# A change to a kernel

A Trainium2 kernel in raw Bass. Each change is traced through the code before it is run; then its result is given, and at the end why.

## The inputs

From the reference program:

~~~python
D_MODEL = 1024
BATCH = 1
SEQ = 256
DEPTH = 1
DEC_BATCH = 8
DEC_SEQ = 8
PAST_LEN = 2048
PAGE_SIZE = 128
DN_HEADS = 8
DN_DK = 128
DN_DV = 128
DN_CONV = 4
DN_CHUNK = 64
GM_WIDTH = 1024
GM_GROUPS = 8
GM_CHUNK = 128
N_EXPERTS = 32
TOP_K = 4
D_EXPERT = 1024
SWIGLU_LIMIT = 7.0
SWIGLU_ALPHA = 1.702
MOE_BLOCK = 128
PLE_DIM = 256
EPS = 1e-6
QK_W = DN_HEADS * DN_DK
V_W = DN_HEADS * DN_DV
QKV_W = 2 * QK_W + V_W
IN_SIZES = (QKV_W, DN_HEADS, DN_HEADS, V_W, GM_WIDTH, GM_WIDTH, D_MODEL, D_MODEL)
IN_COLS = sum(IN_SIZES)
kernel_name = 'hybrid_gdn_chunkmlp_moe_step'
~~~

The reference program's inputs, by name, type and shape:

~~~text
x_prompt: float32 [1, 256, 1024]
x_sample: float32 [8, 8, 1024]
state_delta: float32 [1, 8, 8, 128, 128]
state_conv: float32 [1, 8, 3, 3072]
p_prompt: float32 [1, 1, 256, 256]
p_sample: float32 [1, 8, 8, 256]
norm1_g: float32 [1, 1024]
w_in: float32 [1, 1024, 8208]
conv_w: float32 [1, 4, 3072]
a_log: float32 [1, 8]
dt_bias: float32 [1, 8]
dn_norm_g: float32 [1, 128]
w_proj_a: float32 [1, 1024, 1024]
gm_ln_g: float32 [1, 1024]
gm_ln_b: float32 [1, 1024]
gm_ws: float32 [1, 8, 128, 128]
gm_bs: float32 [1, 8, 128]
w_proj_b: float32 [1, 1024, 1024]
w_out: float32 [1, 1024, 1024]
norm2_g: float32 [1, 1024]
router_w: float32 [1, 1024, 32]
router_b: float32 [1, 32]
moe_w1: float32 [1, 32, 1024, 2048]
moe_b1: float32 [1, 32, 2048]
moe_w2: float32 [1, 32, 1024, 1024]
moe_b2: float32 [1, 32, 1024]
norm3_g: float32 [1, 1024]
ple_w: float32 [1, 256, 1024]
ple_gate_w: float32 [1, 1024, 1024]
final_norm_g: float32 [1024]
~~~

## The kernel

This version passes the check below. Parts that the changes do not touch are left out, as marked.

~~~python
from contextlib import ExitStack
import numpy as np
import concourse.bass as bass
from concourse import mybir
F32 = mybir.dt.float32
BF16 = mybir.dt.bfloat16
I32 = mybir.dt.int32
U32 = mybir.dt.uint32
ALU = mybir.AluOpType
ACT = mybir.ActivationFunctionType
AX = mybir.AxisListType
P = 128
D = 1024
KD = D // P
SEQ, DB, DS = 256, 8, 8
TOK = SEQ + DB * DS
TILES = ((0, 128), (128, 128), (256, 64))
H = 8
QKV = 3 * D
FT = QKV // P
TAPS = 4
G = 8
NE, TOPK = 32, 4
SLOTS = 64
MAXB = NE + TOK * TOPK // SLOTS
PLE = 256
EPS = 1e-6
LIMIT, ALPHA = 7.0, 1.702
COL_AB, COL_GATE, COL_U, COL_V, COL_MA, COL_MB = 3072, 3088, 4112, 5136, 6160, 7184
LEVELS = (7, 7, 3)
FAR = 16384.0
CONST = {}
def _constants():
    i = np.arange(P)
    row, col = i[:, None], i[None, :]
    same8 = (row // DS == col // DS)
    parts = [("ident", row == col), ("ones", np.ones((P, P))),
             ("tri", col >= row), ("tri8", (col >= row) & same8), ("same8", same8),
             ("before", row < col)]
    for lev in range(7):
        n = 1 << lev
        parts.append((f"level{lev}", (row // (2 * n) == col // (2 * n)) & ((row // n) % 2 == 0) & ((col // n) % 2 == 1)))
    parts += [("seq8", row // DS == i[None, :DB]),
              ("slot", np.broadcast_to(i[None, :] % SLOTS, (P, P))),
              ("block", np.broadcast_to(i[None, :SLOTS], (P, SLOTS))),
              ("expert", np.broadcast_to(i[None, :NE], (P, NE))),
# ... lines 47 to 49 left out
    at, out = 0, []
# ... lines 51 to 55 left out
CONSTS = _constants()
NCONST = CONSTS.shape[1]
def hybrid_layer(nc, t):
    ctx = ExitStack()
    with ctx:
        sems = {}
        def sem(name):
            if name not in sems:
                sems[name] = ctx.enter_context(nc.semaphore(name))
            return sems[name]
        arena_words = 53000
        arena = ctx.enter_context(nc.sbuf_tensor("arena", [P, arena_words], F32))
        top = [0]
        def region(words):
            at = top[0]
            top[0] += words
            assert top[0] <= arena_words, top[0]
            return at
        def view(at, *dims):
            n = int(np.prod(dims))
            v = arena[:, at:at + n]
            if len(dims) == 1:
                return v
            names = "abcd"[:len(dims)]
            return v.rearrange(f"p ({' '.join(names)}) -> p {' '.join(names)}",
                               **{k: d for k, d in zip(names, dims)})
        UNIT = 4096
        slot_at = [region(UNIT) for _ in range(6)]
        FRONT_SLOTS = 2
# ... lines 85 to 94 left out
        def cst(name, rows=P, cols=None):
            at, n = CONST[name]
            return arena[0:rows, cst_at + at:cst_at + at + (n if cols is None else cols)]
        ident = cst("ident")
# ... lines 99 to 101 left out
        qkvT = view(qkv_at, FT, TOK)
        gateT = view(gate_at, KD, TOK)
        uT = view(u_at, KD, TOK)
        vtok = view(slot_at[2], 3, D)
        oT = view(qkv_at, H, TOK)
        maT = view(slot_at[2] + 3 * D, H, TOK)
        mbT = view(slot_at[2] + 3 * D + H * TOK, H, TOK)
        rs = view(slot_at[2], 2 * H, TOK)
        ZW = 3 + SEQ + DB * (3 + DS)
        CW = ZW - 3
# ... lines 112 to 121 left out
        def heads(at):
            return view(at, H, P)
        DBm, AT, mT, X, XT, W, rT, r = [heads(scratch + i * 1024) for i in range(8)]
        Al = [DBm, r]
        qd, kd, qS = [heads(x_at + i * 1024) for i in range(3)]
        GR, S, S0x = [heads(big_at + i * 1024) for i in range(3)]
        S0 = [view(v_at + i * 1024, DB, P) for i in range(3)] + [view(big_at + 2048, DB, P)]
        sgm = view(scratch, KD, TOK)
# ... lines 130 to 132 left out
        WT = view(scratch + 5120, G, P)
        WT8 = view(scratch + 6144, G, 64)
# ... lines 135 to 139 left out
        sm = [small_at]
        def small(*dims):
            n = int(np.prod(dims))
            v = view(sm[0], *dims) if len(dims) > 1 else arena[:, sm[0]:sm[0] + n]
            sm[0] += n
            assert sm[0] <= small_at + 1100
            return v
# ... lines 147 to 156 left out
        gce = small(3, 16)
        dcol = small(3, 8)
        gend = small(3, 8)
        tA = small(3, 8)
        tB = small(3, 8)
        msum = small(3)
        mvar = small(3)
        mrs = small(3)
        g_conv = colsT[:, 0:FT * TAPS].rearrange("p (t f) -> p t f", f=FT)
        g1, g2, g3 = (colsT[:, 96 + 8 * i:104 + 8 * i] for i in range(3))
        dng = colsT[:, 120:121]
        mo = [hT_at]
        uslot3 = 5
        def moe(*dims):
            n = int(np.prod(dims))
            v = view(mo[0], *dims) if len(dims) > 1 else arena[:, mo[0]:mo[0] + n]
            mo[0] += n
            assert mo[0] <= small_at
            return v
# ... lines 176 to 216 left out
        ps = ctx.enter_context(nc.psum_tensor("ps", [P, 8, 512], F32))
        pj = [ps[:, 0, :], ps[:, 1, :]]
        def pair(b, n=P):
            return ps[:, b:b + 2, :].rearrange("p a (h c) -> p (a h) c", c=P)[:, :, 0:n]
        G01, G23, G45 = (lambda n=P: pair(2, n)), (lambda n=P: pair(4, n)), (lambda n=P: pair(6, n))
# ... lines 222 to 228 left out
        NCH = len(chunk_src)
        C_GATE, C_U, C_V, C_MA, C_MB, C_PA, C_PB, C_WO = 6, 8, 10, 12, 14, 16, 18, 20
        landed = [sem(f"weights_landed{s}") for s in range(6)]
        used = [sem(f"weights_used{s}") for s in range(6)]
        N_QKV, N_AB, N_GATE, N_U, N_V, N_MA, N_MB, N_YA, N_YB, N_WO, N_END = (
            0, 24, 25, 33, 41, 47, 55, 63, 71, 79, 85)
        free_at = [4 * (c + 1) for c in range(6)]
        for n0, per in ((N_GATE, 4), (N_U, 4), (N_V, 3), (N_MA, 4), (N_MB, 4), (N_YA, 4), (N_YB, 4), (N_WO, 3)):
# ... lines 237 to 239 left out
        def bank_wait(pe, n):
            if n >= 2:
                pe.wait_ge(bank_free[n % 2], n // 2)
        def evacuated(eng, n):
            eng.wait_ge(bank_free[n % 2], n // 2 + 1)
        def chunk_wait(eng, c):
            eng.wait_ge(landed[c % FRONT_SLOTS], 16 * (c // FRONT_SLOTS + 1))
        before = [len([c for c in range(NCH) if c % FRONT_SLOTS == s]) for s in range(6)]
        uslot = [(u + 2) % 6 for u in range(6)]
        class Chain:
            def __init__(self, eng, s):
                self.eng, self.s, self.n = eng, s, 0
            def __call__(self, ins):
                self.n += 1
                ins.then_inc(self.s, 1)
            def wait(self):
                self.eng.wait_ge(self.s, self.n)
            def link(self, ins):
                self(ins)
                self.wait()
# ... lines 260 to 277 left out
            def chunk(c):
                sp.wait_ge(proj_done, free_at[c - FRONT_SLOTS])
                sp.dma_start(slots[c % FRONT_SLOTS], chunk_src[c]).then_inc(landed[c % FRONT_SLOTS], 16)
# ... lines 281 to 285 left out
                sp.wait_ge(sem("S0_new"), h + 1)
                sp.dma_start(t["out_sd_s"][0, :, h].rearrange("b k v -> k b v"), S0[h % 4]).then_inc(sem(f"S0_stored{h % 4}"), 16)
            chunk(C_PA + 1)
            sp.wait_ge(sem("o_normed"), 3)
# ... lines 290 to 311 left out
            def unit_src(e, u):
                if u < 4:
                    return t["moe_w1"][0, e, u * 256:(u + 1) * 256, :].rearrange("(k p) n -> p k n", p=P)
                return t["moe_w2"][0, e, (u - 4) * 512:(u - 3) * 512, :].rearrange("(k p) n -> p k n", p=P)
            def unit_dst(u):
                return slots[uslot[u]].rearrange("p k n -> p (k n)").rearrange("p (k n) -> p k n", k=2 if u < 4 else 4)
# ... lines 318 to 359 left out
            def fill_old(n):
                if n >= 3:
                    pool.wait_ge(sem("conv_done"), n - 2)
                    pool.wait_ge(sem("last3_done"), 2 * (n - 2))
                pool.wait_ge(sem("old_turned"), n // 4 + 1)
                zs = zpad[n % 3][:, 3 + SEQ:].rearrange("p (b j) -> p b j", b=DB)
                pool.tensor_copy(zs[:, :, 0:3], oldT[:, n, :].rearrange("p (b j) -> p b j", b=DB)).then_inc(sem("old_filled"), 1)
            def keep_last(n):
                evacuated(pool, n)
                zs = zpad[n % 3][:, 3 + SEQ:].rearrange("p (b j) -> p b j", b=DB)
                pool.tensor_copy(last3[:, n, 0:3], zpad[n % 3][:, SEQ:SEQ + 3]).then_inc(sem("last3_done"), 1)
                pool.tensor_copy(last3[:, n, 3:27].rearrange("p (b j) -> p b j", b=DB), zs[:, :, DS:DS + 3]).then_inc(sem("last3_done"), 1)
# ... lines 372 to 382 left out
            def load_state(i):
                pool.dma_start(S0[i % 4], t["state_delta"][0, :, i % H].rearrange("b k v -> k b v")).then_inc(sem(f"S0_in{i % 4}"), 16)
# ... lines 385 to 395 left out
                    pool.wait_ge(sem("kS_done"), 1)
# ... lines 397 to 411 left out
                pool.wait_ge(sem("kS_head"), i - 3)
# ... lines 413 to 417 left out
                pool.wait_ge(sem("u_ready"), 3)
# ... lines 419 to 423 left out
            pool.wait_ge(sem("o_normed"), 3)
# ... lines 425 to 440 left out
        def _(pe):
            def mm(out, lhsT, rhs, first, last):
                return pe.matmul(out, lhsT, rhs, start=first, stop=last, skip_group_check=True)
# ... lines 444 to 459 left out
            def features(n, c, m, rhs):
                chunk_wait(pe, c)
                bank_wait(pe, n)
                for k in range(KD):
                    last = mm(pj[n % 2][:, 0:TOK], slots[c % FRONT_SLOTS][:, k, m * P:(m + 1) * P], rhs[:, k, :], k == 0, k == KD - 1)
                last.then_inc(proj_done, 1)
            def rows(n, c, tt, lhs):
                t0, tn = TILES[tt]
                chunk_wait(pe, c)
                bank_wait(pe, n)
                for k in range(KD):
                    last = mm(pj[n % 2][0:tn, :], lhs[:, k, t0:t0 + tn], slots[c % FRONT_SLOTS][:, k, :], k == 0, k == KD - 1)
                last.then_inc(proj_done, 1)
# ... lines 473 to 496 left out
            def fill(count=1):
                for _ in range(count):
                    n = filled[0]
                    filled[0] += 1
                    if n < N_V:
                        features(n, C_GATE + (n - N_GATE) // 4, (n - N_GATE) % 4, hT)
                    elif n < N_MA:
                        rows(n, C_V + (n - N_V) // 3, (n - N_V) % 3, hT)
                    else:
                        features(n, C_MA + (n - N_MA) // 4, (n - N_MA) % 4, hT)
# ... lines 507 to 515 left out
            for tt, (t0, tn) in enumerate(TILES):
# ... lines 517 to 568 left out
                if tt == 1:
                    for h in range(H):
                        mm(G01(tn)[:, h, :], S[:, h, :], qkvT[:, H + h, t0:t0 + tn], True, True)
                        m = mm(G23(tn)[:, h, :], S[:, h, :], qd[:, h, 0:tn], True, True)
                    m.then_inc(sem("kS_done"), 1)
                if tt == 2:
                    for h in range(H):
                        pe.wait_ge(sem(f"S0_in{h % 4}"), 16 * (h // 4 + 1))
                        for b in range(DB):
                            c0 = t0 + DS * b
                            mm(G01()[:, h, DS * b:DS * b + DS], S0[h % 4][:, b, :], qkvT[:, H + h, c0:c0 + DS], True, True)
                            m = mm(G23()[:, h, DS * b:DS * b + DS], S0[h % 4][:, b, :], qd[:, h, DS * b:DS * b + DS], True, True)
                        m.then_inc(sem("kS_head"), 1)
                pe.wait_ge(sem("rT_ready"), tt + 1)
                for h in range(H):
                    m = pe.transpose(G45()[0:tn, h, :], rT[:, h, 0:tn], ident)
                m.then_inc(sem("r_done"), 1)
                pe.wait_ge(sem("r_ready"), tt + 1)
                pe.wait_ge(sem("X_ready"), L0 + LEVELS[tt])
                for h in range(H):
                    m = mm(G01()[0:tn, h, :], XT[0:tn, h, 0:tn], r[0:tn, h, :], True, True)
                m.then_inc(sem("u_done"), 1)
                pe.wait_ge(sem("u_ready"), tt + 1)
                if tt:
                    pe.wait_ge(sem("qS_ready"), tt)
                for h in range(H):
                    m = mm(G23(tn)[:, h, :], W[0:tn, h, :], mT[0:tn, h, 0:tn], True, True)
                m.then_inc(sem("o_done"), 1)
                if tt < 2:
                    for h in range(H):
# ... lines 599 to 605 left out
            for h in range(H):
                pe.wait_ge(sem("uexp_ready"), h + 1)
                if h >= 2:
                    pe.wait_ge(sem("S0_new"), h - 1)
                elif h == 1:
                    pe.wait_ge(sem("o_ready"), 3)
                for a in range(2):
                    mm(ps[:, [6, 4][h % 2] + a, :], kd[0:64, h, :], [X, XT][h % 2][0:64, 4 * a:4 * a + 4, :], True, True).then_inc(sem("S0_product"), 1)
                if h % 2:
                    fill()
            assert filled[0] == N_YA
            pe.wait_ge(sem("mlp_in"), 16 * 12)
            for g in range(G):
                pe.transpose(G01()[:, g, :], wnat[:, g, :], ident)
            for g in range(G):
                m = pe.transpose(G23(64)[0:64, g, :], wnat8[0:64, g, :], ident[0:64, 0:64])
            m.then_inc(sem("wT_done"), 1)
            pe.wait_ge(sem("gated_ready"), 1)
            for i in range(8):
                features(N_YA + i, C_PA + i // 4, i % 4, oT)
            pe.wait_ge(sem("vnorm_ready"), 3)
            pe.wait_ge(sem("WT_ready"), 2)
            for tt, (t0, tn) in enumerate(TILES):
                for a in range(2):
                    for g in range(4 * a, 4 * a + 4):
                        wt = WT[:, g, :] if tt < 2 else WT8[0:64, g, :]
                        m = mm(ps[:, 2 + 2 * tt + a, P * (g % 4):P * (g % 4) + tn], vtok[0:tn, tt, g * P:(g + 1) * P], wt, True, True)
                    m.then_inc(sem("mix_done"), 1)
            pe.wait_ge(sem("us_ready"), 6)
            for i in range(8):
                features(N_YB + i, C_PB + i // 4, i % 4, uT)
            pe.wait_ge(sem("merged"), KD)
# ... lines 638 to 661 left out
            pe.wait_ge(sem("blocks_ready"), 1)
            mm(ps[0:NE, 4, 8:9], cst("tri", NE, NE), cnt[0:NE, 4:5], True, True).then_inc(sem("through_done"), 1)
            pe.wait_ge(sem("rank_ready"), 3)
            for tt, (t0, tn) in enumerate(TILES):
# ... lines 666 to 675 left out
            def select(value):
                pe.wait_ge(sem("psel_ready"), value)
                for tt, (t0, tn) in enumerate(TILES):
                    for g in range(2):
                        m = mm(ps[64 * g:64 * g + 64, 3, :], Psel[0:tn, tt, :], h2[0:tn, tt, 512 * g:512 * g + 512], tt == 0, tt == 2)
                m.then_inc(sem("sel_done"), 1)
            def turn_rows(value):
                pe.wait_ge(sem("xsel_ready"), value)
                for j in range(4):
                    m = pe.transpose(ps[:, 5, P * j:P * j + P], xsel[:, P * j:P * j + P], ident)
                m.then_inc(sem("xT_done"), 1)
            def combine(tt, y_value, free_value):
                t0, tn = TILES[tt]
                if tt == 0:
                    pe.wait_ge(sem("ysb_ready"), y_value)
                    pe.wait_ge(sem("pgT_ready"), y_value)
                pe.wait_ge(sem("comb_free"), free_value)
                for g in range(2):
                    m = mm(ps[:, 6 + g, :], PgT[64 * g:64 * g + 64, t0:t0 + P], y_sb[64 * g:64 * g + 64, :], True, True)
                m.then_inc(sem("comb_done"), 1)
# ... lines 696 to 779 left out
        def _(act):
            ch = Chain(act, sem("act_chain"))
            ACTF = nc.scalar.activation
# ... lines 783 to 793 left out
            def silu_part(n):
                act.wait_ge(sem("conv_done"), n + 1)
                if n >= 2:
                    act.wait_ge(sem("silu_done"), 2 * (n - 1))
                ACTF(sg[n % 2][:, 0:CW], cv[n % 2][:, 0:CW], ACT.Sigmoid).then_inc(sem("sig_done"), 1)
            act.wait_ge(sem("zpad_zero"), 3)
            for n in range(FT):
# ... lines 801 to 810 left out
                if 0 <= m < 2 * H:
                    act.wait_ge(sem("sumsq_done"), m + 1)
                    ACTF(rs[:, m, :], ps[:, 2 + m % 6, 0:TOK], ACT.Copy).then_inc(sem("ln_done"), 1)
            silu_part(FT - 1)
            act.wait_ge(sem("ab_in"), 48)
# ... lines 816 to 821 left out
            ch.link(ACTF(rs, rs, ACT.Ln, bias=cst("eps")))
            ACTF(rs[:, 0:H], rs[:, 0:H], ACT.Exp, bias=cst("qscale"), scale=-0.5).then_inc(sem("rs_ready"), 1)
            ACTF(rs[:, H:2 * H], rs[:, H:2 * H], ACT.Exp, scale=-0.5).then_inc(sem("rs_ready"), 1)
            left = [N_GATE]
            def keep(count=1):
                for _ in range(count):
                    n = left[0]
                    left[0] += 1
                    act.wait_ge(proj_done, n + 1)
                    if N_V <= n < N_MA:
                        half, tt = divmod(n - N_V, 3)
                        tn = TILES[tt][1]
                        if n == N_V:
                            act.wait_ge(sem("qk_normed"), 2)
                        ACTF(vtok[0:tn, tt, 512 * half:512 * half + 512], pj[n % 2][0:tn, :], ACT.Copy).then_inc(bank_free[n % 2], 1)
                    else:
                        dst = gateT if n < N_U else uT if n < N_V else maT if n < N_MB else mbT
                        i = (n - N_GATE) % 8 if n < N_V else (n - N_MA) % 8
                        ACTF(dst[:, i, :], pj[n % 2][:, 0:TOK], ACT.Copy).then_inc(bank_free[n % 2], 1)
            act.wait_ge(sem("gce_ready"), 1)
            ch(ACTF(dcol, dcol, ACT.Exp))
            ch.link(ACTF(gend, gend, ACT.Exp))
            keep(3)
            act.wait_ge(sem("newrows_stored"), 32)
            for tt, (t0, tn) in enumerate(TILES):
                L0 = sum(LEVELS[:tt])
                act.wait_ge(sem("gcrow_done"), tt + 1)
                if tt:
                    act.wait_ge(sem("qd_ready"), tt)
                    act.wait_ge(sem("rT_ready"), tt)
                ACTF(GR[:, :, 0:tn], G45(tn), ACT.Exp).then_inc(sem("GR_ready"), 1)
                act.wait_ge(sem("dd_ready"), tt + 1)
                ACTF(DBm[0:tn, :, 0:tn], DBm[0:tn, :, 0:tn], ACT.Exp).then_inc(sem("dec_ready"), 1)
                keep()
                act.wait_ge(sem("kt_done"), tt + 1)
# ... lines 857 to 861 left out
                for lev in range(LEVELS[tt]):
                    i = L0 + lev
                    if lev:
                        act.wait_ge(sem("W_done"), i + 1)
                        ACTF(W[0:tn, :, 0:tn], G45(tn)[0:tn], ACT.Copy).then_inc(sem("W_ready"), 1)
                    if lev or tt < 2:
                        keep(2 if lev % 2 and tt < 2 else 1)
                act.wait_ge(sem("r_done"), tt + 1)
                ACTF(r[0:tn], G45()[0:tn], ACT.Copy).then_inc(sem("r_ready"), 1)
                act.wait_ge(sem("u_done"), tt + 1)
                ACTF(W[0:tn], G01()[0:tn], ACT.Copy).then_inc(sem("u_ready"), 1)
                keep()
                act.wait_ge(sem("sumsq_done"), 2 * H + tt + 1)
                ACTF(rT[:, :, 0:tn], G01(tn), ACT.Ln, bias=cst("eps"), scale=1.0 / P).then_inc(sem("ln_done"), 1)
                act.wait_ge(sem("ln_done"), 2 * H + tt + 1)
                ACTF(rT[:, :, 0:tn], rT[:, :, 0:tn], ACT.Exp, scale=-0.5).then_inc(sem("rs_ready"), 1)
            act.wait_ge(sem("o_normed"), 3)
            keep()
            ACTF(sgm, gateT, ACT.Sigmoid).then_inc(sem("branch_sig_ready"), 1)
            keep(3)
            assert left[0] == N_YA
            for n in (N_YA - 1, N_YA - 2):
                evacuated(act, n)
            for tt, (t0, tn) in enumerate(TILES):
                ACTF(vtok[0:tn, tt, :], vtok[0:tn, tt, :], ACT.Gelu, accum_out=msum[0:tn, tt:tt + 1]).then_inc(sem("gelu_ready"), 1)
            ACTF(uT, uT, ACT.Gelu).then_inc(sem("ugelu_ready"), 1)
            for tt, (t0, tn) in enumerate(TILES):
                act.wait_ge(sem("vc_ready"), tt + 1)
                ch.link(ACTF(view(scratch + 6656, D)[0:tn], vtok[0:tn, tt, :], ACT.Square, accum_out=mvar[0:tn, tt:tt + 1]))
            ACTF(mrs, mvar, ACT.Sqrt, bias=cst("eps"), scale=1.0 / D).then_inc(sem("ln_std_ready"), 1)
            ACTF(maT, maT, ACT.Sigmoid).then_inc(sem("branch_sig_ready"), 1)
            ACTF(mbT, mbT, ACT.Sigmoid).then_inc(sem("branch_sig_ready"), 1)
            def rms(ready):
                for tt, (t0, tn) in enumerate(TILES):
                    ready(tt)
                    ch(ACTF(h2[0:tn, tt, :], x[0:tn, tt, :], ACT.Square, accum_out=ssq[0:tn, tt:tt + 1]))
                ch.wait()
                ACTF(rstd, ssq, ACT.Sqrt, bias=cst("eps"), scale=1.0 / D).then_inc(sem("rms_ready"), 1)
            rms(lambda tt: evacuated(act, N_WO + 3 + tt))
            for k in range(KD):
                n = N_END + k
                act.wait_ge(sem("hT_done"), KD + k + 1)
                ACTF(h2T[:, k, :], pj[n % 2][:, 0:TOK], ACT.Copy, scale=g2[:, k:k + 1]).then_inc(bank_free[n % 2], 1)
            for tt, (t0, tn) in enumerate(TILES):
                act.wait_ge(sem("top_ready"), tt + 1)
                ACTF(gates[0:tn, tt, 0:TOPK], top8[0:tn, tt, 0:TOPK], ACT.Exp, bias=gates[0:tn, tt, 7:8],
                     accum_out=gsum[0:tn, tt:tt + 1]).then_inc(sem("gexp_ready"), 1)
            act.wait_ge(sem("tables_ready"), 1)
            nb = act.value_load(tab[0:1, 96 + NE - 1:96 + NE], min_val=1, max_val=MAXB)
            def rows_out(value):
                act.wait_ge(sem("sel_done"), value)
                ACTF(xsel, ps[:, 3, :], ACT.Copy).then_inc(sem("xsel_ready"), 1)
            rows_out(1)
            with act.Fori(0, nb) as b:
                act.wait_ge(sem("glu_gate_ready"), b + 1)
                ACTF(s_sb, g_sb, ACT.Sigmoid, scale=ALPHA).then_inc(sem("glu_sig_ready"), 1)
                rows_out(b + 2)
                act.wait_ge(sem("actT_done"), b + 1)
                ACTF(actT.rearrange("p j c -> p (j c)"), ps[:, 4, :], ACT.Copy).then_inc(sem("actT_ready"), 1)
                act.wait_ge(sem("y_done"), b + 1)
                ACTF(y_sb, ps[:, 2, :], ACT.Copy).then_inc(sem("ysb_ready"), 1)
                act.wait_ge(sem("pgT_done"), b + 2)
                ACTF(PgT[:, 0:TOK], ps[:, 4, 0:TOK], ACT.Copy).then_inc(sem("pgT_ready"), 1)
            rms(lambda tt: act.wait_ge(sem("comb_free"), nb * 3 + 4))
            for k in range(KD + 2):
# ... lines 927 to 940 left out
        def _(dve):
            ch = Chain(dve, sem("dve_chain"))
            TT, TS, STT = dve.tensor_tensor, dve.tensor_scalar, dve.scalar_tensor_tensor
            def over_heads(ap, rows, n):
                return ap.rearrange("p (a c) -> p a c", a=1).broadcast_to([rows, H, n])
# ... lines 946 to 954 left out
            def normalise(k, dst):
                dve.wait_ge(sem("rms_ready"), k)
                ch.link(dve.reciprocal(rstd, rstd))
                for tt, (t0, tn) in enumerate(TILES):
                    yield TS(dst[0:tn, tt, :], x[0:tn, tt, :], rstd[0:tn, tt:tt + 1], None, ALU.mult)
            for m in normalise(1, x):
                m.then_inc(sem("xn_ready"), 1)
            def samples(w):
                return w[:, 3 + SEQ:3 + SEQ + DB * (3 + DS)].rearrange("p (b j) -> p b j", b=DB)[:, :, 0:DS]
            def silu_mul(n):
                dve.wait_ge(sem("sig_done"), n + 1)
                TT(qkvT[:, n, 0:SEQ], cv[n % 2][:, 0:SEQ], sg[n % 2][:, 0:SEQ], ALU.mult).then_inc(sem("silu_done"), 1)
                TT(qkvT[:, n, SEQ:TOK].rearrange("p (b j) -> p b j", b=DB), samples(cv[n % 2]), samples(sg[n % 2]),
                   ALU.mult).then_inc(sem("silu_done"), 1)
# ... lines 969 to 989 left out
            def wide8(ap):
                return ap.rearrange("p (a c) -> p a c", a=1).broadcast_to([P, 3, 8])
# ... lines 992 to 1003 left out
            for i in range(2):
                dve.wait_ge(sem("rs_ready"), i + 1)
                TT(qkvT[:, H * i:H * i + H, :], qkvT[:, H * i:H * i + H, :], rs[:, H * i:H * i + H, :], ALU.mult).then_inc(sem("qk_normed"), 1)
            dve.memset(gce, 0.0).then_inc(sem("zeroed"), 1)
            dve.wait_ge(sem("zeroed"), 5)
            dve.wait_ge(sem("cum_done"), 1)
            ch(dve.tensor_copy(gce[0:64, 2, :], ps[0:64, 7, 32:48]))
            ch.link(dve.tensor_copy(gce[:, 0:2, :], ps[:, 7, 0:32].rearrange("p (a c) -> p a c", a=2)))
            ch(dve.tensor_copy(gend, gce[:, :, 8:16]))
            TT(dcol, gce[:, :, 8:16], gce[:, :, 0:8], ALU.subtract).then_inc(sem("gce_ready"), 1)
            for tt, (t0, tn) in enumerate(TILES):
                L0 = sum(LEVELS[:tt])
# ... lines 1016 to 1021 left out
                TT(X[0:tn, :, 0:tn], over_heads(tri, tn, tn),
                   gg[0:tn, tt, :].rearrange("p (a c) -> p a c", c=1).broadcast_to([tn, H, tn]), ALU.mult).then_inc(sem("RH_ready"), 1)
                dve.wait_ge(sem("GR_ready"), tt + 1)
                if tt:
                    dve.wait_ge(sem("X_ready"), L0)
                for h in range(H):
                    m = TS(DBm[0:tn, h, 0:tn], G45(tn)[0:tn, h, :], gce[0:tn, tt, h:h + 1], 0.0, ALU.subtract, ALU.min)
                m.then_inc(sem("dd_ready"), 1)
                if tt == 0:
                    dve.wait_ge(sem("act_chain"), 9)
                    TT(dcol, dcol, beta, ALU.mult).then_inc(sem("dcol_ready"), 1)
                dve.wait_ge(sem("dec_ready"), tt + 1)
                for h in range(H):
# ... lines 1035 to 1037 left out
                if tt:
                    dve.wait_ge(sem("o_done"), tt)
                    dve.wait_ge(sem("Al_ready"), L0)
                TT(AT[0:tn, :, 0:tn], G01(tn)[0:tn], DBm[0:tn, :, 0:tn], ALU.mult).then_inc(sem("AT_ready"), 1)
                TT(mT[0:tn, :, 0:tn], G23(tn)[0:tn], DBm[0:tn, :, 0:tn], ALU.mult).then_inc(sem("mT_ready"), 1)
                for lev in range(LEVELS[tt]):
                    i = L0 + lev
                    last = lev == LEVELS[tt] - 1
                    if lev == 0:
                        dve.wait_ge(sem("Al_ready"), i + 1)
                        dve.wait_ge(sem("W_done"), i + 1)
                        ch(TT(XT[0:tn, :, 0:tn], over_heads(cst("ident", tn, tn), tn, tn), Al[0][0:tn, :, 0:tn], ALU.subtract))
                        TT(X[0:tn, :, 0:tn], over_heads(cst("ident", tn, tn), tn, tn), G45(tn)[0:tn], ALU.subtract).then_inc(sem("X_ready"), 1)
                    else:
                        dve.wait_ge(sem("D_done"), i - tt)
                        dve.wait_ge(sem("X_ready"), i)
                        if not last:
                            ch(TT(X[0:tn, :, 0:tn], X[0:tn, :, 0:tn], G01(tn)[0:tn], ALU.subtract))
                        TT(XT[0:tn, :, 0:tn], XT[0:tn, :, 0:tn], G23(tn)[0:tn], ALU.subtract).then_inc(sem("X_ready"), 1)
                vT = qkvT[:, 2 * H:3 * H, t0:t0 + tn]
                if tt == 0:
                    dve.tensor_copy(rT[:, :, 0:tn], vT).then_inc(sem("rT_ready"), 1)
                else:
                    if tt == 1:
                        dve.wait_ge(sem("kS_done"), 1)
                    else:
                        dve.wait_ge(sem("kS_head"), H)
                    ch.link(TT(rT[:, :, 0:tn], G01(tn), GR[:, :, 0:tn], ALU.mult))
                    TT(rT[:, :, 0:tn], vT, rT[:, :, 0:tn], ALU.subtract).then_inc(sem("rT_ready"), 1)
                    dve.tensor_copy(qS[:, :, 0:tn], G23(tn)).then_inc(sem("qS_ready"), 1)
                o = oT[:, :, t0:t0 + tn]
                dve.wait_ge(sem("o_done"), tt + 1)
                dve.wait_ge(sem("qd_ready"), tt + 1)
                if tt == 0:
                    ch.link(dve.tensor_copy(o, G23(tn)))
                else:
                    dve.wait_ge(sem("qS_ready"), tt)
                    ch.link(TT(o, qS[:, :, 0:tn], G23(tn), ALU.add))
                TT(qS[:, :, 0:tn], o, o, ALU.mult).then_inc(sem("osq_ready"), 1)
                dve.wait_ge(sem("osq_ready"), tt + 1)
                dve.nop().then_inc(sem("o_ready"), 1)
                if tt == 0:
                    dve.wait_ge(sem("S_done"), 1)
                    dve.tensor_copy(S, G45()).then_inc(sem("S_ready"), 1)
                elif tt == 1:
                    dve.wait_ge(sem("S_done"), 2)
# ... lines 1084 to 1087 left out
                dve.wait_ge(sem("rs_ready"), 2 + tt + 1)
                TT(o, o, rT[:, :, 0:tn], ALU.mult).then_inc(sem("o_normed"), 1)
            for h in range(H):
                dve.wait_ge(sem(f"S0_in{h % 4}"), 16 * (3 + h // 4))
# ... lines 1092 to 1094 left out
                bank = [6, 4][h % 2]
                TT(S0[h % 4].rearrange("p b v -> p (b v)"), S0[h % 4].rearrange("p b v -> p (b v)"),
                   ps[:, bank:bank + 2, :].rearrange("p a c -> p (a c)"), ALU.add).then_inc(sem("S0_new"), 1)
            dve.wait_ge(sem("gelu_ready"), 3)
            ch.link(TS(msum, msum, 1.0 / D, None, ALU.mult))
            for tt, (t0, tn) in enumerate(TILES):
                TS(vtok[0:tn, tt, :], vtok[0:tn, tt, :], msum[0:tn, tt:tt + 1], None, ALU.subtract).then_inc(sem("vc_ready"), 1)
            dve.wait_ge(sem("ln_std_ready"), 1)
            ch.link(dve.reciprocal(mrs, mrs))
            dve.wait_ge(sem("mlp_in"), 16 * 12)
            dve.wait_ge(sem("vc_ready"), 3)
            for tt, (t0, tn) in enumerate(TILES):
                ch.link(STT(vtok[0:tn, tt, :], vtok[0:tn, tt, :], mrs[0:tn, tt:tt + 1], lng[0:tn], ALU.mult, ALU.mult))
                TT(vtok[0:tn, tt, :], vtok[0:tn, tt, :], lnb[0:tn], ALU.add).then_inc(sem("vnorm_ready"), 1)
            dve.wait_ge(sem("branch_sig_ready"), 1)
            dve.wait_ge(sem("o_normed"), 3)
            ch(TT(gateT, gateT, sgm, ALU.mult))
            ch.wait()
            STT(oT, oT, dng, gateT, ALU.mult, ALU.mult).then_inc(sem("gated_ready"), 1)
            dve.wait_ge(sem("wT_done"), 1)
            TT(WT, G01(), over_heads(cst("tri"), P, P), ALU.mult).then_inc(sem("WT_ready"), 1)
            TT(WT8[0:64], G23(64)[0:64], over_heads(cst("tri8", 64, 64), 64, 64), ALU.mult).then_inc(sem("WT_ready"), 1)
            def merge_a(i):
                n = N_YA + i
                dve.wait_ge(proj_done, n + 1)
                dve.wait_ge(sem("gated_ready"), 1)
                TT(mixT[:, i, :], maT[:, i, :], pj[n % 2][:, 0:TOK], ALU.mult).then_inc(bank_free[n % 2], 1)
            dve.wait_ge(sem("branch_sig_ready"), 3)
            for i in range(8):
                merge_a(i)
            dve.wait_ge(sem("ugelu_ready"), 1)
            for tt, (t0, tn) in enumerate(TILES):
                for a in range(2):
# ... lines 1128 to 1135 left out
                    else:
# ... lines 1137 to 1139 left out
                        ch.link(m)
                    TT(uT[:, 4 * a:4 * a + 4, t0:t0 + tn], uT[:, 4 * a:4 * a + 4, t0:t0 + tn], st, ALU.mult).then_inc(sem("us_ready"), 1)
            dve.wait_ge(sem("us_ready"), 6)
            for i in range(8):
                n = N_YB + i
                dve.wait_ge(proj_done, n + 1)
                evacuated(dve, N_YA + 6)
                evacuated(dve, N_YA + 7)
                tmp = [stmp, stmp2][i % 2][:, 0:TOK]
                if i >= 2:
                    dve.wait_ge(sem("merged"), i - 1)
                TT(tmp, mbT[:, i, :], pj[n % 2][:, 0:TOK], ALU.mult).then_inc(bank_free[n % 2], 1)
                evacuated(dve, n)
                TT(mixT[:, i, :], mixT[:, i, :], tmp, ALU.add).then_inc(sem("merged"), 1)
            dve.wait_ge(sem("x_in"), 64)
            for half in range(2):
                for tt, (t0, tn) in enumerate(TILES):
                    n = N_WO + 3 * half + tt
                    dve.wait_ge(proj_done, n + 1)
                    xa = x[0:tn, tt, 512 * half:512 * half + 512]
                    TT(xa, xa, pj[n % 2][0:tn, :], ALU.add).then_inc(bank_free[n % 2], 1)
            for n in (N_WO + 4, N_WO + 5):
                evacuated(dve, n)
# ... lines 1163 to 1166 left out
            for tt, (t0, tn) in enumerate(TILES):
                R = slice(0, tn)
# ... lines 1169 to 1171 left out
                ch(dve.max_index(idx8[R, tt, :].bitcast(U32), top8[R, tt, :], logit[R, tt, :]))
                TS(gates[R, tt, 7:8], top8[R, tt, 0:1], -1.0, None, ALU.mult).then_inc(sem("top_ready"), 1)
                ch.wait()
                ch(dve.tensor_copy(idxf[R, tt, :], idx8[R, tt, :].bitcast(U32)))
# ... lines 1176 to 1192 left out
            for tt, (t0, tn) in enumerate(TILES):
                R = slice(0, tn)
# ... lines 1195 to 1212 left out
            for tt, (t0, tn) in enumerate(TILES):
                R = slice(0, tn)
# ... lines 1215 to 1224 left out
            def pick(b):
                for tt, (t0, tn) in enumerate(TILES):
                    m = TS(Psel[0:tn, tt, :], cst("slot", tn, SLOTS), posb[0:tn, tt, bass.ds(b, 1)] if not isinstance(b, int)
                           else posb[0:tn, tt, b:b + 1], None, ALU.is_equal)
                m.then_inc(sem("psel_ready"), 1)
            def rows_turned(value):
                dve.wait_ge(sem("xT_done"), value)
                TT(xselT.rearrange("p (g j) s -> p g j s", g=2), ps[:, 5, :].rearrange("p (j g s) -> p g j s", j=4, g=2),
                   g2.rearrange("p (g j a) -> p g j a", g=2, a=1).broadcast_to([P, 2, 4, SLOTS]), ALU.mult).then_inc(sem("xselT_ready"), 1)
# ... lines 1234 to 1278 left out
INS = ("x_prompt", "x_sample", "state_delta", "state_conv", "p_prompt", "p_sample", "norm1_g", "w_in", "conv_w",
# ... lines 1280 to 1282 left out
OUTS = (("out_yp", (1, SEQ, D)), ("out_ys", (DB, DS, D)), ("out_sd_p", (1, 1, H, P, P)), ("out_sc_p", (1, 1, TAPS - 1, QKV)),
        ("out_sd_s", (1, DB, H, P, P)), ("out_sc_s", (1, DB, TAPS - 1, QKV)), ("out_gv", (1, DB, DS, D)))
def kernel(**inputs):
# ... lines 1286 to 1289 left out
    for name in INS:
        a = np.ascontiguousarray(inputs[name])
        arrays[f"in_{name}"] = a
        tensors[name] = nc.dram_tensor(f"in_{name}", a.shape, mybir.dt.from_np(a.dtype), kind="ExternalInput").ap()
    arrays["in_consts"] = CONSTS
    tensors["consts"] = nc.dram_tensor("in_consts", CONSTS.shape, F32, kind="ExternalInput").ap()
    for name, shape in OUTS:
        tensors[name] = nc.dram_tensor(name, shape, F32, kind="ExternalOutput").ap()
# ... lines 1298 to 1301 left out
~~~

## The check

Each version is built for the chip and then run in the instruction-level simulator with its race detector on. The run must end, and the outputs must be finite and agree with the reference within bounds. A version can fail by a data race, a semaphore race, a deadlock, NaN or inf, wrong values, a read of memory that it has not written, or a refusal by the build. The simulator fills memory that was never written with NaN and refuses most reads of bytes that still belong to an earlier tile.

## Change 1, to the kernel above

~~~diff
--- before.py
+++ after.py
@@ -40,7 +40,7 @@
     for lev in range(7):
         n = 1 << lev
         parts.append((f"level{lev}", (row // (2 * n) == col // (2 * n)) & ((row // n) % 2 == 0) & ((col // n) % 2 == 1)))
-    parts += [("seq8", row // DS == i[None, :DB]),
+    parts += [("seq8", row % 64 // DS == i[None, :DB]),
               ("slot", np.broadcast_to(i[None, :] % SLOTS, (P, P))),
               ("block", np.broadcast_to(i[None, :SLOTS], (P, SLOTS))),
               ("expert", np.broadcast_to(i[None, :NE], (P, NE))),
@@ -157,6 +157,7 @@
         gce = small(3, 16)
         dcol = small(3, 8)
         gend = small(3, 8)
+        kdec = small(8)
         tA = small(3, 8)
         tB = small(3, 8)
         msum = small(3)
@@ -571,28 +572,35 @@
                         mm(G01(tn)[:, h, :], S[:, h, :], qkvT[:, H + h, t0:t0 + tn], True, True)
                         m = mm(G23(tn)[:, h, :], S[:, h, :], qd[:, h, 0:tn], True, True)
                     m.then_inc(sem("kS_done"), 1)
+                if tt < 2:
+                    pe.wait_ge(sem("rT_ready"), tt + 1)
+                for h in range(H):
+                    m = pe.transpose(G45()[0:tn, h, :], rT[:, h, 0:tn] if tt < 2 else qkvT[:, 2 * H + h, t0:t0 + tn], ident)
+                m.then_inc(sem("r_done"), 1)
                 if tt == 2:
                     for h in range(H):
                         pe.wait_ge(sem(f"S0_in{h % 4}"), 16 * (h // 4 + 1))
-                        for b in range(DB):
-                            c0 = t0 + DS * b
-                            mm(G01()[:, h, DS * b:DS * b + DS], S0[h % 4][:, b, :], qkvT[:, H + h, c0:c0 + DS], True, True)
-                            m = mm(G23()[:, h, DS * b:DS * b + DS], S0[h % 4][:, b, :], qd[:, h, DS * b:DS * b + DS], True, True)
+                        if h >= 2:
+                            pe.wait_ge(sem("kS_read"), h - 1)
+                        for a in range(2):
+                            bank, states = 2 + 2 * (h % 2) + a, S0[h % 4][:, 4 * a:4 * a + 4, :]
+                            mm(ps[0:64, bank, :], qkvT[:, H + h, t0:t0 + tn], states, True, True)
+                            m = mm(ps[64:128, bank, :], qd[:, h, 0:tn], states, True, True)
                         m.then_inc(sem("kS_head"), 1)
-                pe.wait_ge(sem("rT_ready"), tt + 1)
-                for h in range(H):
-                    m = pe.transpose(G45()[0:tn, h, :], rT[:, h, 0:tn], ident)
-                m.then_inc(sem("r_done"), 1)
-                pe.wait_ge(sem("r_ready"), tt + 1)
+                        if h % 4 == 3:
+                            fill()
+                pe.wait_ge(sem("r_ready"), tt + 1 if tt < 2 else 2 + H)
                 pe.wait_ge(sem("X_ready"), L0 + LEVELS[tt])
                 for h in range(H):
                     m = mm(G01()[0:tn, h, :], XT[0:tn, h, 0:tn], r[0:tn, h, :], True, True)
                 m.then_inc(sem("u_done"), 1)
                 pe.wait_ge(sem("u_ready"), tt + 1)
-                if tt:
-                    pe.wait_ge(sem("qS_ready"), tt)
+                if tt == 1:
+                    pe.wait_ge(sem("qS_ready"), 1)
                 for h in range(H):
-                    m = mm(G23(tn)[:, h, :], W[0:tn, h, :], mT[0:tn, h, 0:tn], True, True)
+                    m = mm(G23(tn)[:, h, :], W[0:tn, h, :], mT[0:tn, h, 0:tn], True, tt < 2)
+                    if tt == 2:
+                        m = mm(G23(tn)[:, h, :], r[:, h, :], ident[:, 64:128], False, True)
                 m.then_inc(sem("o_done"), 1)
                 if tt < 2:
                     for h in range(H):
@@ -611,18 +619,21 @@
                     pe.wait_ge(sem("o_ready"), 3)
                 for a in range(2):
                     mm(ps[:, [6, 4][h % 2] + a, :], kd[0:64, h, :], [X, XT][h % 2][0:64, 4 * a:4 * a + 4, :], True, True).then_inc(sem("S0_product"), 1)
-                if h % 2:
+                if h % 4 == 3:
                     fill()
             assert filled[0] == N_YA
+            pe.wait_ge(sem("gated_ready"), 1)
+            for i in range(4):
+                features(N_YA + i, C_PA, i, oT)
             pe.wait_ge(sem("mlp_in"), 16 * 12)
+            pe.wait_ge(sem("S0_new"), H)
             for g in range(G):
                 pe.transpose(G01()[:, g, :], wnat[:, g, :], ident)
             for g in range(G):
                 m = pe.transpose(G23(64)[0:64, g, :], wnat8[0:64, g, :], ident[0:64, 0:64])
             m.then_inc(sem("wT_done"), 1)
-            pe.wait_ge(sem("gated_ready"), 1)
-            for i in range(8):
-                features(N_YA + i, C_PA + i // 4, i % 4, oT)
+            for i in range(4, 6):
+                features(N_YA + i, C_PA + 1, i - 4, oT)
             pe.wait_ge(sem("vnorm_ready"), 3)
             pe.wait_ge(sem("WT_ready"), 2)
             for tt, (t0, tn) in enumerate(TILES):
@@ -631,6 +642,8 @@
                         wt = WT[:, g, :] if tt < 2 else WT8[0:64, g, :]
                         m = mm(ps[:, 2 + 2 * tt + a, P * (g % 4):P * (g % 4) + tn], vtok[0:tn, tt, g * P:(g + 1) * P], wt, True, True)
                     m.then_inc(sem("mix_done"), 1)
+            for i in range(6, 8):
+                features(N_YA + i, C_PA + 1, i - 4, oT)
             pe.wait_ge(sem("us_ready"), 6)
             for i in range(8):
                 features(N_YB + i, C_PB + i // 4, i % 4, uT)
@@ -840,6 +853,7 @@
                         ACTF(dst[:, i, :], pj[n % 2][:, 0:TOK], ACT.Copy).then_inc(bank_free[n % 2], 1)
             act.wait_ge(sem("gce_ready"), 1)
             ch(ACTF(dcol, dcol, ACT.Exp))
+            ch(ACTF(kdec[0:64], gce[0:64, 2, 0:8], ACT.Exp))
             ch.link(ACTF(gend, gend, ACT.Exp))
             keep(3)
             act.wait_ge(sem("newrows_stored"), 32)
@@ -866,8 +880,15 @@
                         ACTF(W[0:tn, :, 0:tn], G45(tn)[0:tn], ACT.Copy).then_inc(sem("W_ready"), 1)
                     if lev or tt < 2:
                         keep(2 if lev % 2 and tt < 2 else 1)
-                act.wait_ge(sem("r_done"), tt + 1)
-                ACTF(r[0:tn], G45()[0:tn], ACT.Copy).then_inc(sem("r_ready"), 1)
+                if tt < 2:
+                    act.wait_ge(sem("r_done"), tt + 1)
+                    ACTF(r[0:tn], G45()[0:tn], ACT.Copy).then_inc(sem("r_ready"), 1)
+                else:
+                    keep()
+                    for s, (_, sn) in enumerate(TILES):
+                        ACTF(vtok[0:sn, s, :], vtok[0:sn, s, :], ACT.Gelu, accum_out=msum[0:sn, s:s + 1]).then_inc(sem("gelu_ready"), 1)
+                    ACTF(uT, uT, ACT.Gelu).then_inc(sem("ugelu_ready"), 1)
+                    keep()
                 act.wait_ge(sem("u_done"), tt + 1)
                 ACTF(W[0:tn], G01()[0:tn], ACT.Copy).then_inc(sem("u_ready"), 1)
                 keep()
@@ -876,21 +897,17 @@
                 act.wait_ge(sem("ln_done"), 2 * H + tt + 1)
                 ACTF(rT[:, :, 0:tn], rT[:, :, 0:tn], ACT.Exp, scale=-0.5).then_inc(sem("rs_ready"), 1)
             act.wait_ge(sem("o_normed"), 3)
-            keep()
             ACTF(sgm, gateT, ACT.Sigmoid).then_inc(sem("branch_sig_ready"), 1)
-            keep(3)
+            keep(2)
             assert left[0] == N_YA
             for n in (N_YA - 1, N_YA - 2):
                 evacuated(act, n)
-            for tt, (t0, tn) in enumerate(TILES):
-                ACTF(vtok[0:tn, tt, :], vtok[0:tn, tt, :], ACT.Gelu, accum_out=msum[0:tn, tt:tt + 1]).then_inc(sem("gelu_ready"), 1)
-            ACTF(uT, uT, ACT.Gelu).then_inc(sem("ugelu_ready"), 1)
+            ACTF(maT, maT, ACT.Sigmoid).then_inc(sem("branch_sig_ready"), 1)
+            ACTF(mbT, mbT, ACT.Sigmoid).then_inc(sem("branch_sig_ready"), 1)
             for tt, (t0, tn) in enumerate(TILES):
                 act.wait_ge(sem("vc_ready"), tt + 1)
                 ch.link(ACTF(view(scratch + 6656, D)[0:tn], vtok[0:tn, tt, :], ACT.Square, accum_out=mvar[0:tn, tt:tt + 1]))
             ACTF(mrs, mvar, ACT.Sqrt, bias=cst("eps"), scale=1.0 / D).then_inc(sem("ln_std_ready"), 1)
-            ACTF(maT, maT, ACT.Sigmoid).then_inc(sem("branch_sig_ready"), 1)
-            ACTF(mbT, mbT, ACT.Sigmoid).then_inc(sem("branch_sig_ready"), 1)
             def rms(ready):
                 for tt, (t0, tn) in enumerate(TILES):
                     ready(tt)
@@ -1028,7 +1045,8 @@
                     m = TS(DBm[0:tn, h, 0:tn], G45(tn)[0:tn, h, :], gce[0:tn, tt, h:h + 1], 0.0, ALU.subtract, ALU.min)
                 m.then_inc(sem("dd_ready"), 1)
                 if tt == 0:
-                    dve.wait_ge(sem("act_chain"), 9)
+                    dve.wait_ge(sem("act_chain"), 10)
+                    ch.link(TS(kdec[0:64], kdec[0:64], -1.0, None, ALU.mult))
                     TT(dcol, dcol, beta, ALU.mult).then_inc(sem("dcol_ready"), 1)
                 dve.wait_ge(sem("dec_ready"), tt + 1)
                 for h in range(H):
@@ -1057,21 +1075,29 @@
                 vT = qkvT[:, 2 * H:3 * H, t0:t0 + tn]
                 if tt == 0:
                     dve.tensor_copy(rT[:, :, 0:tn], vT).then_inc(sem("rT_ready"), 1)
-                else:
-                    if tt == 1:
-                        dve.wait_ge(sem("kS_done"), 1)
-                    else:
-                        dve.wait_ge(sem("kS_head"), H)
+                elif tt == 1:
+                    dve.wait_ge(sem("kS_done"), 1)
                     ch.link(TT(rT[:, :, 0:tn], G01(tn), GR[:, :, 0:tn], ALU.mult))
                     TT(rT[:, :, 0:tn], vT, rT[:, :, 0:tn], ALU.subtract).then_inc(sem("rT_ready"), 1)
                     dve.tensor_copy(qS[:, :, 0:tn], G23(tn)).then_inc(sem("qS_ready"), 1)
+                else:
+                    dve.wait_ge(sem("r_done"), 3)
+                    for h in range(H):
+                        dve.wait_ge(sem("kS_head"), h + 1)
+                        bank = 2 + 2 * (h % 2)
+                        mask8 = cst("seq8").rearrange("p (a c) -> p a c", c=1)
+                        TT(X, ps[:, bank:bank + 2, :].rearrange("p a (b v) -> p (a b) v", v=P), mask8.broadcast_to([P, DB, P]),
+                           ALU.mult).then_inc(sem("kS_read"), 1)
+                        dve.wait_ge(sem("kS_read"), h + 1)
+                        ch.link(dve.tensor_reduce(r[:, h, :], X.rearrange("p b v -> p v b"), AX.X, ALU.add))
+                        STT(r[0:64, h, :], r[0:64, h, :], kdec[0:64, h:h + 1], G45()[0:64, h, :], ALU.mult, ALU.add).then_inc(sem("r_ready"), 1)
                 o = oT[:, :, t0:t0 + tn]
                 dve.wait_ge(sem("o_done"), tt + 1)
                 dve.wait_ge(sem("qd_ready"), tt + 1)
-                if tt == 0:
+                if tt != 1:
                     ch.link(dve.tensor_copy(o, G23(tn)))
                 else:
-                    dve.wait_ge(sem("qS_ready"), tt)
+                    dve.wait_ge(sem("qS_ready"), 1)
                     ch.link(TT(o, qS[:, :, 0:tn], G23(tn), ALU.add))
                 TT(qS[:, :, 0:tn], o, o, ALU.mult).then_inc(sem("osq_ready"), 1)
                 dve.wait_ge(sem("osq_ready"), tt + 1)
@@ -1095,32 +1121,39 @@
                 bank = [6, 4][h % 2]
                 TT(S0[h % 4].rearrange("p b v -> p (b v)"), S0[h % 4].rearrange("p b v -> p (b v)"),
                    ps[:, bank:bank + 2, :].rearrange("p a c -> p (a c)"), ALU.add).then_inc(sem("S0_new"), 1)
+                if h == 1:
+                    dve.wait_ge(sem("branch_sig_ready"), 1)
+                    dve.wait_ge(sem("o_normed"), 3)
+                    ch.link(TT(gateT, gateT, sgm, ALU.mult))
+                elif h == 4:
+                    STT(oT, oT, dng, gateT, ALU.mult, ALU.mult).then_inc(sem("gated_ready"), 1)
             dve.wait_ge(sem("gelu_ready"), 3)
             ch.link(TS(msum, msum, 1.0 / D, None, ALU.mult))
             for tt, (t0, tn) in enumerate(TILES):
                 TS(vtok[0:tn, tt, :], vtok[0:tn, tt, :], msum[0:tn, tt:tt + 1], None, ALU.subtract).then_inc(sem("vc_ready"), 1)
-            dve.wait_ge(sem("ln_std_ready"), 1)
-            ch.link(dve.reciprocal(mrs, mrs))
-            dve.wait_ge(sem("mlp_in"), 16 * 12)
-            dve.wait_ge(sem("vc_ready"), 3)
-            for tt, (t0, tn) in enumerate(TILES):
+            def norm_v(tt):
+                tn = TILES[tt][1]
+                if tt == 0:
+                    dve.wait_ge(sem("ln_std_ready"), 1)
+                    ch.link(dve.reciprocal(mrs, mrs))
+                    dve.wait_ge(sem("mlp_in"), 16 * 12)
+                    dve.wait_ge(sem("vc_ready"), 3)
                 ch.link(STT(vtok[0:tn, tt, :], vtok[0:tn, tt, :], mrs[0:tn, tt:tt + 1], lng[0:tn], ALU.mult, ALU.mult))
                 TT(vtok[0:tn, tt, :], vtok[0:tn, tt, :], lnb[0:tn], ALU.add).then_inc(sem("vnorm_ready"), 1)
-            dve.wait_ge(sem("branch_sig_ready"), 1)
-            dve.wait_ge(sem("o_normed"), 3)
-            ch(TT(gateT, gateT, sgm, ALU.mult))
-            ch.wait()
-            STT(oT, oT, dng, gateT, ALU.mult, ALU.mult).then_inc(sem("gated_ready"), 1)
-            dve.wait_ge(sem("wT_done"), 1)
-            TT(WT, G01(), over_heads(cst("tri"), P, P), ALU.mult).then_inc(sem("WT_ready"), 1)
-            TT(WT8[0:64], G23(64)[0:64], over_heads(cst("tri8", 64, 64), 64, 64), ALU.mult).then_inc(sem("WT_ready"), 1)
             def merge_a(i):
                 n = N_YA + i
                 dve.wait_ge(proj_done, n + 1)
                 dve.wait_ge(sem("gated_ready"), 1)
                 TT(mixT[:, i, :], maT[:, i, :], pj[n % 2][:, 0:TOK], ALU.mult).then_inc(bank_free[n % 2], 1)
             dve.wait_ge(sem("branch_sig_ready"), 3)
-            for i in range(8):
+            for i in range(4):
+                merge_a(i)
+                if i:
+                    norm_v(i - 1)
+            dve.wait_ge(sem("wT_done"), 1)
+            TT(WT, G01(), over_heads(cst("tri"), P, P), ALU.mult).then_inc(sem("WT_ready"), 1)
+            TT(WT8[0:64], G23(64)[0:64], over_heads(cst("tri8", 64, 64), 64, 64), ALU.mult).then_inc(sem("WT_ready"), 1)
+            for i in range(4, 6):
                 merge_a(i)
             dve.wait_ge(sem("ugelu_ready"), 1)
             for tt, (t0, tn) in enumerate(TILES):
@@ -1140,6 +1173,8 @@
                         ch.link(m)
                     TT(uT[:, 4 * a:4 * a + 4, t0:t0 + tn], uT[:, 4 * a:4 * a + 4, t0:t0 + tn], st, ALU.mult).then_inc(sem("us_ready"), 1)
             dve.wait_ge(sem("us_ready"), 6)
+            for i in range(6, 8):
+                merge_a(i)
             for i in range(8):
                 n = N_YB + i
                 dve.wait_ge(proj_done, n + 1)
~~~

### Trace

1. The diff in order.
- `seq8` becomes periodic over 64 rows.
- `kdec = small(8)` is new.
- PE, tile 2: V is transposed directly from `qkvT`. The state product goes to banks 2+2*(h%2)+a, with k rows in 0:64 and q rows in 64:128. Waits on `kS_read` and on `r_ready` 10 are new, and `r` accumulates into G23. Two fills move.
- PE: features 63 to 66 move before the wnat transposes. `S0_new` 8 is added, and features 69 and 70 follow the mix.
- ACT: `kdec` exp is new. Gelus move into tile 2, maT/mbT sigmoids move earlier, and keeps are redistributed.
- DVE: `kdec` is negated, and an r loop goes through X. gateT/oT gating moves into the S0 loop, `norm_v` is interleaved, and merges are split 4/2/2.

2. seq8 values. Rows 0:64 are unchanged. Rows 64:127 formerly matched nothing and now repeat the pattern. Pool's or DVE's left-out uses feed `[X, XT][h % 2][0:64, ...]`, and rows 0:64 are the same there. `_constants` is partly left out, but the appended shape stays [128, 8].

3. kdec. ACT reads `gce[0:64, 2, 0:8]` after `gce_ready`, which follows the linked gce copies. Formerly the dcol and gend exps ended the chain at 9. With one more `ch` it ends at 10, and DVE waits for 10 before negating. `ch.link` then orders the negation before later DVE use. The space grows by 8 words of 1100; the left-out small() calls prevent a total.

4. Early transpose into G45 (banks 6, 7) for tile 2. Do others still use the banks? The last reader there is ACT's W copy for level 2. The D products need W, so PE has passed `W_ready`. The V part of `qkvT` was written before `rT_ready` 2, which DVE raised after consuming V and on which PE waited. It is settled. The overlay `oT` covers only heads 0..7, so V is intact. Shape: [128,64] in, [64,128] out, matching G45()[0:64].

5. Products over banks 2..5. h=0 writes 2,3 and h=1 writes 4,5. Before this, DVE's last level reads G23 for XT. The old head products wrote G23 at the same point, so any ordering wait sits in the left-out PE lines ahead of it. The diff removes none there.
h=2 waits `kS_read` 1 (head 0 read) and h=7 waits 6 (head 5, the same banks). Each output is 4*128 = 512 fp32, one bank. The q half writes partitions 64:128, two other quadrants, so its start flag leaves the k half's bits alone, as the Trainium skill's PSUM page states for zero regions. PE writes these halves in issue order.

6. DVE r loop. It waits `r_done` 3, then `kS_head` h+1. The first write of X comes after `r_done`, past all PE level reads of X. `r` aliases `Al[1]`, whose PE reads also precede `r_done`. TT has one PSUM input and one SBUF mask [128,8,1] broadcast to [128,8,128]. The reduce is held behind `kS_read`, and the STT behind the link. STT takes r from SBUF, kdec and one PSUM input, all starting in quadrant 0.
The next TT overwrites X after the linked reduce. All 128 rows of r are written, so nothing unset is read.

7. Arithmetic. Row t<64: the mask picks sequence t//8, so r = v - exp(gc)*(k·S0). Formerly G01*GR was subtracted from v; same quantity. Rows 64+t hold the qd·S0 row. In G23, `r[:, h, :]` against `ident[:, 64:128]` gives out[v, j] = r[64+j, v], added to the W·mT product. The accumulating matmul follows its own start matmul at once, and only then does head h+1's start clear bits in the bank. o is therefore a plain copy for tile 2.

8. `r_ready` now has ACT incrementing (1, 2) and DVE (3..10). Could the wait for 1 or 2 be met by DVE? DVE's first needs `r_done` 3, raised by PE after it passed `r_ready` 2. Waits and counts stay separated. The wait for 10 covers reads of banks 2..7 before u and o are written.

9. Removed signals. `rT_ready` now tops at 2 and `qS_ready` at 1. Printed waits: ACT uses tt (at most 2), PE only tt<2; qS waits are 1. Left-out waits cannot be checked. ACT's Ln into rT in tile 2 follows `sumsq_done`, downstream of DVE instructions queued after the tile 1 read of rT. qS is rewritten after `o_done` 3, after PE's tile 1 sum of squares.

10. State loads. Pool waits `kS_head` i-3 before filling slot i%4; i=4 needs head 0 and i=11 needs head 7. PE h=4 needs load 4. DVE waits nothing from Pool inside the r loop, so PE, DVE and Pool form no cycle.

11. Fills and keeps. Old: PE did four in the S0 loop (59..62), ACT four afterwards. New: PE gives two in the product loop and two in the S0 loop; ACT keeps two around the gelus and two later. Both totals hold, so each ends at N_YA. ACT's keeps are 58 and 59 before `u_done`, then 60, with 61 and 62 last. PE has issued through 59 by h=7 without needing `u_done`. Fill 60 or 61 only needs evacuations 58 or 59. No cycle. Chunk 15 waits only for 55 projections; SP's queue position is left out.

12. Early Gelu. Is vtok (n 41..46) or uT (33..40) complete? keep of 58 waited `proj_done` 59, and PE's bank_wait(58) had waited evacuation 56. ACT copies through 56 are complete.

13. Gating. At h=1 DVE waits for sgm; ACT reaches it after `o_normed` 3 with no dependence on the S0 loop. sgm spans scratch 0..2559 (DBm, AT, part of mT), dead after `o_done` 3; X begins at 3072. The STT at h=4 follows the linked product.

14. Features 63..66. 63 and 64 need 61, 62 evacuated by ACT. 65 and 66 need merge_a(0) and merge_a(1). merge_a(1) precedes norm_v(0), so even proj_done 67 is independent of `mlp_in`. norm_v(0) waits for `ln_std_ready`, fed by vc_ready issued earlier. maT and mbT sigmoids follow evacuations of 61, 62. Then `S0_new` 8 guards banks 4,5 before G23 is written.

15. Last merges. Features 67, 68 need merges 2, 3; `wT_done` precedes them on PE. Mix waits `WT_ready` 2. Features 69, 70 need merges 4, 5, done before the mix loop. Feature 71 needs merge 6, queued after `us_ready` 6, and PE reaches it after the same count. All eight evacuations stay in order.

16. Earlier `gated_ready`, and maT rows 6, 7 read after `us_ready` 6: would a loader that waits on either overwrite kd or maT? maT row 6 sits in slot 3. Those loader waits are left out, so a race remains possible but nothing printed shows it.

17. Weighing. The riskiest new access is the reuse of banks 2..5 and X in the head loop, closed by `kS_read` h-1 and the linked reduce. The values agree and no cycle appears. What remains is hidden loader waits relying on moved signals, with a race the likeliest form. The forecast is a pass.

Verdict before the run: it passes the check (chance of passing: 80 in 100).

### Result

The version passed the check.

## Why change 1 passed

A near version failed with a data race:

~~~text
PsumBankConflict: PSUM bank conflict (core 0): PE WRITE(ps) and the earlier PE WRITE(ps) both use PSUM bank 4, partitions 0-31, and nothing orders them: the earlier instruction is PE instruction #1138 and engine PE is only synchronized with PE instructions through #1137. PSUM collision: two Tensor Engine matmuls from different row tiles (stationary operands at SBUF partitions 0 and 64, tiling mode 64x128) write the same PSUM bank quadrant (partitions 0-127 and 0-127) without ordering. The PE array runs different row tiles of one tiling mode concurrently; on trn2 this is NRT error 1004 (PSUM_COLLISION) at 4 or more fp32 columns per matmul and silently wrong sums at 1-2 columns.
[cut]
~~~

From that version to this one:

~~~diff
--- before.py
+++ after.py
@@ -601,5 +601,5 @@
                     m = mm(G23(tn)[:, h, :], W[0:tn, h, :], mT[0:tn, h, 0:tn], True, tt < 2)
                     if tt == 2:
-                        m = mm(G23(tn)[:, h, :], r[64:128, h, :], cst("ident")[64:128, 64:128], False, True)
+                        m = mm(G23(tn)[:, h, :], r[:, h, :], ident[:, 64:128], False, True)
                 m.then_inc(sem("o_done"), 1)
                 if tt < 2:
~~~

The easiest place to break was the tile 2 pair of matmuls into `G23(tn)[:, h, :]`. `G23` is `pair(4)`, banks 4 and 5. The first matmul contracts 64 rows, `W[0:tn, h, :]` with `mT[0:tn, h, 0:tn]`, so its stationary operand starts at partition 0. The near version added the q·S0 rows with `r[64:128, h, :]`. That is also a 64-row operand but starts at partition 64, a second row tile of the same 64x128 mode. The message reports exactly these, "stationary operands at SBUF partitions 0 and 64", writing bank 4. PE instruction #1138 and its partner are likely this pair, or neighbours from adjacent heads.

The rule stands in the message and in the Trainium skill's PSUM page: different row tiles may not write one bank at once, and software must order them.

The passing line uses `r[:, h, :]` with `ident[:, 64:128]`, a full 128-row contraction, so no second 64-row tile exists. The sum is unchanged: rows 0:64 of `ident[:, 64:128]` are zero, and `r[0:64, h, :]` is finite because the DVE loop wrote it before `r_ready` reached `2 + H`. The split `ps[0:64, bank, :]` and `ps[64:128, bank, :]` in the head loop is different: both contract 128 rows from partition 0, so they share the row tile, and their outputs lie on different partitions.

On a chip. No chip run of this version is shown, and a pass in the simulator leaves that open.

The trace in hindsight. The forecast was right. The trace did not ask the deciding question. Step 7 checked the sum and the order of start flags in `G23`, but not which row tiles the two operands occupy. It also did not say that rows 0:64 of `ident[:, 64:128]` are zero, the reason a full contraction is harmless. Step 5 judged the head loop's partition halves by zero regions and issue order, not by row tiles. Step 17 named the head loop as riskiest, not the accumulating pair. Steps 3, 5, 9, 11 and 16 leaned in part on left-out lines; the simulator pass settles their doubts about waits and loader order for this run only.

To carry over. When a change adds a matmul into a PSUM bank that a partial-row matmul also writes, compare the start partition and row count of both stationary operands. Two 64-row operands at partitions 0 and 64 are different row tiles, and in one tiling mode issue order on PE does not keep their writes to the same PSUM bank quadrant apart.
